# A change to a kernel

A Trainium2 kernel in raw Bass. Each change is traced through the code before it is run; then its result is given, and at the end why.

## The inputs

From the reference program:

~~~python
D_MODEL = 1024
BATCH = 1
SEQ = 1024
DEPTH = 1
CHUNK = 64
HEAD_DIM = 64
A_HEADS = 8
A_KV_HEADS = 2
A_GROUP = A_HEADS // A_KV_HEADS
A_WINDOW = 128
A_WIN_CHUNKS = A_WINDOW // CHUNK
REL_BUCKETS = 32
REL_MAX_DIST = 128
B_HEADS = 4
B_KEY_DIM = 64
B_VAL_DIM = 64
C_HEADS = 4
C_HEAD_DIM = 64
C_GROUPS = 2
C_STATE = 64
C_CONV = 4
D_HEADS = 4
D_QBLOCK = 128
N_BRANCH = 4
A_Q_W = A_HEADS * HEAD_DIM
A_KV_W = A_KV_HEADS * HEAD_DIM
B_K_W = B_HEADS * B_KEY_DIM
B_V_W = B_HEADS * B_VAL_DIM
C_INNER = C_HEADS * C_HEAD_DIM
C_BC_W = C_GROUPS * C_STATE
C_CONV_DIM = C_INNER + 2 * C_BC_W
D_W = D_HEADS * HEAD_DIM
IN_SPLITS = (A_Q_W, A_KV_W, A_KV_W, B_K_W, B_K_W, B_V_W, B_V_W, C_INNER, C_CONV_DIM, C_HEADS, D_W, D_W, D_W, D_HEADS, N_BRANCH * D_MODEL)
D_IN = sum(IN_SPLITS)
N_EXPERTS = 64
N_EXPERT_GROUPS = 8
TOPK_GROUPS = 4
TOP_K = 6
EXPERT_FF = 256
SHARED_FF = 256
ROUTED_SCALE = 2.5
MOE_BLOCK = 128
MOE_BLOCKS_PER_STEP = 8
DEEPNORM_ALPHA = (2.0 * DEPTH) ** 0.25
~~~

The reference program's inputs, by name, type and shape:

~~~text
x: float32 [1, 1024, 1024]
ln_in_g: float32 [1024]
ln_in_b: float32 [1024]
w_in: float32 [1, 1024, 7432]
a_sinks: float32 [1, 8]
rel_bias: float32 [32, 8]
b_lower_bounds: float32 [1, 256]
b_norm_w: float32 [1, 256]
c_conv_w: float32 [1, 4, 512]
c_conv_b: float32 [1, 512]
c_dt_bias: float32 [1, 4]
c_a_log: float32 [1, 4]
c_d_skip: float32 [1, 4]
c_norm_w: float32 [1, 256]
d_f_bias: float32 [1, 4]
w_br_a: float32 [1, 512, 1024]
w_br_b: float32 [1, 256, 1024]
w_br_c: float32 [1, 256, 1024]
w_br_d: float32 [1, 256, 1024]
w_out: float32 [1, 1024, 1024]
ln1_g: float32 [1, 1024]
ln1_b: float32 [1, 1024]
w_router: float32 [1, 1024, 64]
router_bias: float32 [1, 64]
w_exp_gate: float32 [1, 64, 1024, 256]
w_exp_up: float32 [1, 64, 1024, 256]
w_exp_down: float32 [1, 64, 256, 1024]
w_sh_gate: float32 [1, 1024, 256]
w_sh_up: float32 [1, 1024, 256]
w_sh_down: float32 [1, 256, 1024]
ln2_g: float32 [1, 1024]
ln2_b: float32 [1, 1024]
~~~

## The kernel

This version passes the check below. Parts that the changes do not touch are left out, as marked.

~~~python
from contextlib import ExitStack
import numpy as np
import concourse.bass as bass
from concourse import mybir
F32 = mybir.dt.float32
BF16 = mybir.dt.bfloat16
U32 = mybir.dt.uint32
I32 = mybir.dt.int32
ALU = mybir.AluOpType
ACT = mybir.ActivationFunctionType
AX = mybir.AxisListType
P = 128
D = 1024
T = 1024
KT = D // P
NT = T // P
HALF = 512
# ... lines 18 to 22 left out
NE, TOPK, GROUPS, TOPG = 64, 6, 8, 4
FF = 256
# ... lines 25 to 31 left out
GATES_B, GATES_C, GATES_D = 0, 3, 12
SPILLED = GATES_B + GATES_C + GATES_D
# ... lines 34 to 36 left out
HT0 = 0
YT0 = HT0 + KT * T
W0 = YT0 + 10 * T
SLOT = KT * 256
# ... lines 41 to 49 left out
        self.pieces, self.units = pieces, units
def bcast(ap, shape):
    return ap.to_broadcast(shape)
def setup(nc, ctx, ins):
    g = Shared()
    g.nc, g.ctx, g.ins = nc, ctx, ins
# ... lines 56 to 58 left out
    def keep(name):
        return nc.alloc_semaphore(name=name)
    def sem(name):
        stage_sems.append(keep(name))
        return stage_sems[-1]
# ... lines 64 to 67 left out
    g.sb, g.sem, g.keep, g.release = sb, sem, keep, release
    g.arena = sb("arena", [P, ARENA])
    def region(at, *dims):
        n = int(np.prod(dims))
        assert at + n <= ARENA
        names = "abcd"[:len(dims)]
        ap = g.arena[:, at:at + n]
        if len(dims) == 1:
            return ap
        kw = {c: d for c, d in zip(names, dims)}
        return ap.rearrange(f"p ({' '.join(names)}) -> p {' '.join(names)}", **kw)
    g.region = region
    g.bank = ctx.enter_context(nc.psum_tensor("banks", [P, 8, HALF], F32))
    g.hT = region(HT0, KT, T)
    g.yT = region(YT0, 10, T)
# ... lines 83 to 99 left out
    g.rows = sb("rows", [8, T])
# ... lines 101 to 108 left out
    g.index, g.list, g.flag = sb("index", [P, 4, 4], U32), sb("list", [P, 4, 2]), sb("flag", [P, 1])
# ... lines 110 to 113 left out
    g.proj_ready, g.proj_read = keep("proj_ready"), keep("proj_read")
    g.w_loaded = [keep("w_loaded0"), keep("w_loaded1")]
    return g
def plan_slots(g):
    w = g.ins["w_in"][0].rearrange("(k p) n -> p k n", p=P)
    S = []
    def slot(pieces, units):
        S.append(Slot(pieces=[(at, w[:, :, c:c + n]) for at, c, n in pieces], units=units))
    def whole(c):
        return [(0, c, 256)]
    def fm(dst, col=0, width=P):
# ... lines 125 to 149 left out
    g.S = S
# ... lines 151 to 163 left out
    g.slots_merge = len(S)
    gate_slots(g, SPILLED, KT // 2 * 4)
    g.U = [u if len(u) == 2 else (n, u) for n, s in enumerate(S) for u in s.units]
    g.first_unit = [sum(len(s.units) for s in S[:n]) for n in range(len(S) + 1)]
    g.gate_unit = [u for u, (n, unit) in enumerate(g.U) if unit[4] is None]
    g.gate_number = {u: v for v, u in enumerate(g.gate_unit)}
    g.gates = g.nc.dram_tensor("gates", [4 * SPILLED, P, HALF], F32, kind="Internal").ap()
    g.spilled = g.keep("spilled")
def gate_slots(g, first, last, whole_units=True):
    w = g.ins["w_in"][0].rearrange("(k p) n -> p k n", p=P)
    for q in range(first, last):
        jj, b = divmod(q, 4)
        c = GATE + b * D + jj * 256
        units = [("fm", i * P, P, h, None) for i in range(2) for h in range(2)] if whole_units else []
        g.S.append(Slot(pieces=[(0, w[:, :, c:c + 256])], units=units))
# ... lines 179 to 181 left out
    for at, src in g.S[n].pieces:
# ... lines 183 to 185 left out
def proj_bank(g, u, banks):
    return g.bank[:, banks[u % len(banks)], :]
def project_unit(g, pe, u, banks):
    for q in range(KT):
        project_part(g, pe, u, q, banks)
def project_part(g, pe, u, q, banks):
    n, (kind, col, width, at, _) = g.U[u]
# ... lines 193 to 196 left out
    w, bank = g.wslot[n % 2], proj_bank(g, u, banks)
    if kind == "fm":
        mm = pe.matmul(bank[0:width], w[:, q, col:col + width], g.hT[:, q, at * HALF:(at + 1) * HALF],
                       start=(q == 0), stop=(q == KT - 1))
# ... lines 201 to 210 left out
    n, (kind, col, width, at, place) = g.U[u]
    act.wait_ge(g.proj_ready, u + 1)
    bank = proj_bank(g, u, banks)
    for dst, src in place(act, at, bank if kind == "tm" else bank[0:width]):
        ins = act.activation(dst, src, ACT.Copy)
# ... lines 216 to 230 left out
def stager(g, act, first_slot, last_slot, staging):
    units = list(range(g.first_unit[first_slot], g.first_unit[last_slot]))
# ... lines 233 to 251 left out
def norm_in_and_project(g):
    nc, sem, bank = g.nc, g.sem, g.bank
# ... lines 254 to 270 left out
    banks = g.banks = (6, 7)
# ... lines 272 to 277 left out
    lbd, lb1, sig, gate, keyed, floored, logged, scanned, cleared = map(sem, (
# ... lines 279 to 283 left out
    N = len(g.block_out)
    half = slice(0, 4), slice(4, 8)
    tok = [[g.hT[:, k, h * HALF:(h + 1) * HALF] for h in range(2)] for k in half]
    t1, t2 = g.region(R2 + 4096, 4, HALF), g.region(R2 + 6144, 4, HALF)
    t3, t4 = g.region(R3 + 2056, 4, HALF), g.region(R3 + 4 * (T + 3), 4, HALF)
# ... lines 289 to 293 left out
    tsum, wsum, prod, copied, joined, crossed = (g.block_sems[n] for n in "tsum wsum prod copied joined crossed".split())
# ... lines 295 to 301 left out
    def kept(n, r):
        a, b = g.block_out[n]
        place = {0: (a, 0), 1: (a, 0), 2: (a, 1), 5: (a, 1), 4: (b, 1), 3: (b, 0), 6: (b, 0)}[r]
# ... lines 305 to 315 left out
    with nc.Block() as block:
# ... lines 317 to 355 left out
        def _(pool):
# ... lines 357 to 370 left out
            def mix_weights(n):
                loaded(pool, n)
                (a11, a12), (a21, a22) = weights(n)
                s1, s2, s4 = sums(n)
# ... lines 375 to 487 left out
        def _(dve):
# ... lines 489 to 551 left out
            def join(n):
                dve.wait_ge(prod, 7 * n + 2)
                dve.wait_ge(copied, 4 * n + 1)
                dve.tensor_tensor(kept(n, 1), kept(n, 1), block_bank(n, 1), ALU.add).then_inc(joined, 1)
                dve.wait_ge(prod, 7 * n + 4)
                dve.tensor_copy(kept(n, 3), block_bank(n, 1)).then_inc(joined, 1)
                dve.wait_ge(prod, 7 * n + 6)
                dve.wait_ge(copied, 4 * n + 2)
                dve.tensor_tensor(kept(n, 5), kept(n, 5), block_bank(n, 1), ALU.add).then_inc(joined, 1)
# ... lines 561 to 586 left out
        def _(pe):
# ... lines 588 to 614 left out
            def block_part(n, r):
                (a11, a12), (a21, a22) = weights(n)
                s1, s2, s4 = sums(n)
                third = t3 if n < 4 else t3_late
                left, right, b, alone = ((a11, tok[0][0], 0, True), (a12, tok[1][0], 1, True), (s2, t2, 0, False),
# ... lines 620 to 664 left out
def mixer(sync, gpsimd, tensor, vector, scalar):
    part = Shared()
    part.sync, part.gpsimd, part.tensor, part.vector, part.scalar = sync, gpsimd, tensor, vector, scalar
# ... lines 668 to 700 left out
def mix_a(g):
    nc, sem, bank = g.nc, g.sem, g.bank
# ... lines 703 to 707 left out
    N = NT * 4
# ... lines 709 to 725 left out
    def tensor(pe):
# ... lines 727 to 734 left out
        def turn(u):
# ... lines 736 to 765 left out
    def vector(dve):
        dve.wait_ge(masked, 6)
        def row_max(u):
            m, j = divmod(u, 4)
            p = probs[u % 4]
            if u >= 4:
                dve.wait_ge(pT_ready, u - 3)
            dve.tensor_copy(p[:, :, 256:257], sinks[:, :, j:j + 1]).then_inc(sunk, 1)
            dve.wait_ge(scores, u + 1)
            for h in range(2):
                dve.tensor_tensor_reduce(
                    out=p[:, h, HD + lo(m):256], in0=bank[:, score_bank(u, h), lo(m):WIN],
                    in1=g.biasA[:, 4 * h + j, lo(m):], scale=0.125, scalar=g.sinks[:, 4 * h + j:4 * h + j + 1],
                    op0=ALU.add, op1=ALU.max, accum_out=maxA[:, m, h, j:j + 1]).then_inc(rowmax, 1)
            dve.wait_ge(rowmax, 2 * (u + 1))
            dve.tensor_scalar(negA[:, m, :, j], maxA[:, m, :, j], -1.0, None, ALU.mult).then_inc(negmax, 1)
        def turned(u):
            m, j = divmod(u, 4)
            dve.wait_ge(pT_ready, u + 1)
            if j == 0 and m >= 2:
                dve.wait_ge(pv_done, m - 1)
            dve.tensor_copy(probsT[m % 2][:, :, :, j, :],
                            bank[:, 2, :].rearrange("p (a b n) -> p a b n", a=2, b=2)).then_inc(pT_read, 1)
        def weigh(u):
            m, j = divmod(u, 4)
            dve.wait_ge(probs_done, 2 * (u + 1))
            dve.reciprocal(sumA[:, m, :, j], sumA[:, m, :, j]).then_inc(rden, 1)
        for i in range(N + 3):
            if i < N:
                row_max(i)
            if 1 <= i < N + 1:
                weigh(i - 1)
            if i >= 3:
                turned(i - 3)
    def scalar(act):
        stage = stager(g, act, g.slots_a, g.slots_b, None)
        for u in range(N + 1):
            if u < N:
                m, j = divmod(u, 4)
                act.wait_ge(negmax, u + 1)
                act.wait_ge(sunk, u + 1)
                for h in range(2):
                    p = probs[u % 4][:, h, HD + lo(m):257]
                    act.activation(p, p, ACT.Exp, bias=negA[:, m, h, j:j + 1],
                                   accum_out=sumA[:, m, h, j:j + 1]).then_inc(probs_done, 1)
            if u:
                m, j = divmod(u - 1, 4)
                act.wait_ge(rden, u)
                for h in range(2):
                    p = probs[(u - 1) % 4][:, h, HD + lo(m):256]
                    act.activation(p, p, ACT.Copy, scale=sumA[:, m, h, j:j + 1]).then_inc(scaled, 1)
            stage(2 * u // KT)
            if u >= 9 and u % 4 == 1:
                read_yT(act, u // 4 - 2)
        for m in range(NT - 2, NT):
            read_yT(act, m)
        stage()
    return mixer(sync, None, tensor, vector, scalar)
def mix_b(g):
    nc, sem, bank = g.nc, g.sem, g.bank
    N = 2 * NT
# ... lines 827 to 829 left out
    at = WK + 2048
# ... lines 831 to 867 left out
    def gpsimd(pool):
        def subtract(u):
# ... lines 870 to 1006 left out
    def tensor(pe):
# ... lines 1008 to 1041 left out
        def outputs(u):
# ... lines 1043 to 1049 left out
            pe.matmul(out, qdec, state[:, j].rearrange("p h n -> p (h n)"), start=True, stop=True,
                      skip_group_check=True)
# ... lines 1052 to 1084 left out
def mix_c(g):
    nc, sem, bank = g.nc, g.sem, g.bank
# ... lines 1087 to 1090 left out
    at = WK
    sp_rows, dec_rows, ab = g.region(at, T)[0:8], g.rows[:], g.region(at + 1024, T)[0:8]
    keep = g.region(at + 2048, T)[0:8]
# ... lines 1094 to 1106 left out
    middle, left = g.region(R3 + HALF, HALF).bitcast(BF16)[0:8], g.region(R3 + 1027, T)[0:8]
# ... lines 1108 to 1133 left out
        pool.tensor_copy(pieces[third[0]], dec_rows).then_inc(s["split"], 1)
        pool.wait_ge(s["split"], 4)
        pool.tensor_tensor(left, dec_rows, pieces[third[0]], ALU.subtract).then_inc(s["split"], 1)
        pool.wait_ge(s["split"], 5)
        pool.tensor_copy(middle, left).then_inc(s["split"], 1)
        pool.wait_ge(s["split"], 6)
        pool.tensor_copy(pieces[third[1]], middle).then_inc(s["split"], 1)
        pool.wait_ge(s["split"], 7)
        pool.tensor_tensor(pieces[third[2]], left, middle, ALU.subtract).then_inc(s["split"], 1)
# ... lines 1143 to 1241 left out
        dve.tensor_tensor_scan(dec_rows, keep, dec_rows, 0.0, ALU.mult, ALU.add).then_inc(s["summed"], 1)
# ... lines 1243 to 1380 left out
def mix_d(g):
    nc, sem, bank = g.nc, g.sem, g.bank
    N = 2 * NT
# ... lines 1384 to 1391 left out
    first = len(g.block_out)
# ... lines 1393 to 1402 left out
    t1, t2 = g.region(R3 + 2056, 4, HALF), g.region(R2 + 3072, 4, HALF)
    t3, t4 = g.region(R2 + 5120, 4, HALF), g.region(R3 + 4 * (T + 3), 4, HALF)
# ... lines 1405 to 1438 left out
    def gpsimd(pool):
        def mix_weights(n):
            loaded(pool, n)
            (a11, a12), (a21, a22) = weights(n)
            s1, s2, s4 = mixed[n % 2]
            pool.tensor_tensor(s1, a21, a22, ALU.add).then_inc(s["wsum"], 1)
            pool.wait_ge(s["wsum"], 4 * (first + n) + 1)
            pool.tensor_tensor(a21, a11, a21, ALU.subtract).then_inc(s["wsum"], 1)
            pool.tensor_tensor(s2, s1, a11, ALU.subtract).then_inc(s["wsum"], 1)
            pool.wait_ge(s["wsum"], 4 * (first + n) + 3)
            pool.tensor_tensor(s4, a12, s2, ALU.subtract).then_inc(s["wsum"], 1)
# ... lines 1450 to 1461 left out
    def gate_part(pe, n, r, k):
        (a11, a12), (a21, a22) = weights(n)
        s1, s2, s4 = mixed[n % 2]
        left, right, b, alone = ((a11, tok[0][0], 0, True), (a12, tok[1][0], 1, True), (s2, t2, 0, False),
# ... lines 1466 to 1480 left out
        mm = pe.matmul(gate_bank(n, b), left[:, k, :], right[:, k, :], start=(alone and k == 0), stop=(k == 3),
                       skip_group_check=True)
        if k == 3:
            mm.then_inc(s["prod"], 1)
    def tensor(pe):
# ... lines 1486 to 1506 left out
        def turn(t):
# ... lines 1508 to 1519 left out
        def values(t):
# ... lines 1521 to 1524 left out
            for kt in range(i + 1):
                for e in range(2):
                    h = 2 * c + e
                    mm = pe.matmul(bank[rows_of(e), 5, 0:P], g.vD[:, kt, h * HD:(h + 1) * HD],
                                   probsT[:, e * (i + 1) + kt, :], start=(kt == 0), stop=(kt == i),
                                   skip_group_check=True)
            mm.then_inc(s["pv"], 1)
        for t in range(N):
            left = len(parts) // (N - t)
            score(t)
            fill(4, ("score", t))
            fill(4, ("weigh", t))
            turn(t)
            fill(max(left - 8 - 2 * (len(groups(t)) - 1), 2) if t + 1 < N else len(parts), ("values", t))
            values(t)
    def vector(dve):
        dve.tensor_scalar(g.rows[:], g.rows[:], -8.0, None, ALU.mult).then_inc(s["drop"], 1)
        dve.memset(floor[:], 8 * NEG).then_inc(s["drop"], 1)
        dve.tensor_tensor(t1, tok[0][1], tok[0][0], ALU.subtract).then_inc(s["tsum"], 1)
        dve.tensor_tensor(t3, tok[1][1], tok[0][1], ALU.subtract).then_inc(s["tsum"], 1)
        dve.wait_ge(s["tsum"], 6)
        dve.tensor_tensor(t2, tok[1][1], t1, ALU.subtract).then_inc(s["tsum"], 1)
        dve.wait_ge(s["tsum"], 8)
        dve.tensor_tensor(t4, tok[1][0], t2, ALU.subtract).then_inc(s["tsum"], 1)
        joined = [0]
        def join(point):
            for x in range(joined[0], done[point]):
                n, r = divmod(x, 7)
                if r in (1, 3, 5):
                    dve.wait_ge(s["prod"], 7 * first + x + 1)
                    if r == 3:
                        dve.wait_ge(g.spilled, 16 * (gate + 4 * n))
                        dve.tensor_copy(kept[3], gate_bank(n, 1)).then_inc(s["joined"], 1)
                    else:
                        dst = kept[r // 4]
                        dve.wait_ge(s["copied"], 4 * (first + n) + 1 + r // 4)
                        dve.tensor_tensor(dst, dst, gate_bank(n, 1), ALU.add).then_inc(s["joined"], 1)
            joined[0] = done[point]
        def biased(t, e):
            i, c = divmod(t, 2)
            n = (i + 1) * P
            dve.wait_ge(s["S"], 2 * t + 1 + e)
# ... lines 1567 to 1574 left out
        def weigh(t):
            dve.wait_ge(s["P"], 2 * t + 2)
            dve.reciprocal(den[:, t], den[:, t]).then_inc(s["rd"], 1)
        def turned(t):
            if t:
                dve.wait_ge(s["pv"], t)
            for k, tiles in enumerate(groups(t)):
                if k:
                    join(("turn", t, k))
                dve.wait_ge(s["pT"], first_turn[t] + k + 1)
                dve.tensor_copy(probsT[:, tiles.start:tiles.stop, :].rearrange("p a n -> p (a n)"),
                                bank[:, 4, 0:len(tiles) * P]).then_inc(s["pTr"], 1)
        join("start")
        dve.wait_ge(s["drop"], 2)
        for t in range(N):
# ... lines 1590 to 1593 left out
            join(("score", t))
            weigh(t)
            join(("weigh", t))
            turned(t)
            join(("values", t))
    def scalar(act):
        copied = [0]
        def copy(point):
            for x in range(copied[0], done[point]):
                n, r = divmod(x, 7)
                if r % 2 == 0:
                    act.wait_ge(s["prod"], 7 * first + x + 1)
                    if r == 0:
                        act.wait_ge(g.spilled, 16 * (gate + 4 * n))
                    if r == 6:
                        act.wait_ge(s["crossed"], first + n + 1)
                    act.activation(kept[r // 2], gate_bank(n, 0), ACT.Copy).then_inc(s["copied"], 1)
            copied[0] = done[point]
        copy("start")
        for t in range(N):
            i, c = divmod(t, 2)
            n = (i + 1) * P
            for e in range(2):
                act.wait_ge(s["neg"], 2 * t + 1 + e)
                act.activation(probs[e][:, 0:n], probs[e][:, 0:n], ACT.Exp, bias=neg[:, t, e:e + 1],
                               accum_out=den[:, t, e:e + 1]).then_inc(s["P"], 1)
            copy(("score", t))
            act.wait_ge(s["rd"], t + 1)
            for e in range(2):
                act.activation(probs[e][:, 0:n], probs[e][:, 0:n], ACT.Copy,
                               scale=den[:, t, e:e + 1]).then_inc(s["sc"], 1)
            copy(("values", t))
            act.wait_ge(s["pv"], t + 1)
            act.activation(g.yT[:, 8 + c, i * P:(i + 1) * P], bank[:, 5, 0:P], ACT.Copy).then_inc(s["yTr"], 1)
    return mixer(sync, gpsimd, tensor, vector, scalar)
WBR = R1
MERGED = WBR + 10 * D
WOUT = MERGED + KT * T
# ... lines 1632 to 1656 stand in the diff
            if b == 0:
                for h in range(2):
                    sp.dma_start(wbr[h * HD:(h + 1) * HD, 0:4, :], w[0][256 * h:256 * (h + 1), :].rearrange(
# ... lines 1660 to 1729 stand in the diff
LISTS = 47104
WOUT_K = 6
DELAY = 4
LAG = 3
# ... lines 1734 to 1740 stand in the diff
    base = g.base = g.region(BASE, NT, D)
    def h1T(m):
        return merged[:, :, m * P:(m + 1) * P]
    at = LISTS
    def take(*dims):
        nonlocal at
        ap = g.region(at, *dims)
        at += int(np.prod(dims))
        return ap
    g.values = take(NT * NE * 6 // 2).bitcast(BF16).rearrange("p (m e v k) -> p m e v k", m=NT, e=NE, v=2)
    g.pos = take(NT, NE)
# ... lines 1752 to 1756 left out
    wsel, exact, tok1, wsum = take(NE), take(NE), take(NT), take(8)[:, 0:1]
    assert at <= LISTS + 3328
    at = SHARED + 8704
    hid, hidT = take(FF), take(2, P)
    hot, hotg = take(TOPK, NE), take(TOPG, GROUPS)
    silu = take(FF)
    before, ones = take(P // 2).bitcast(BF16), take(P // 2).bitcast(BF16)
    assert at <= MERGED
    over, ones64, iota48 = g.over, g.ones64, g.iota48
    gidx, tidx = g.sb("gidx", [P, 8], U32), g.sb("tidx", [P, 8], U32)
    stats, mv = g.sb("stats1", [P, 2, 6]), g.sb("mv1", [P, 2])
    rstd = g.sb("rstd1", [P, 1])
    g.shift, g.iota = g.sb("shift", [P, 48]), g.sb("iota", [P, P])
    g.ovexp, g.ovn = g.sb("ovexp", [P, 48], I32), g.sb("ovn", [P, 1], I32)
    g.h1_rows = nc.dram_tensor("h1_rows", [T, D], F32, kind="Internal").ap()
    h1_stored = [sem(f"h1_stored{m}") for m in range(NT)]
# ... lines 1773 to 1779 stand in the diff
    flat2 = lambda a: bank[:, a:a + 2, :].rearrange("p b n -> p (b n)")
    up_bank = [5, 5, 5, 5, 1, 3, 1, 5]
    def mix_bank(m):
        return 6 if m == 1 else 0
    h_in = [sem(f"h_in{m}") for m in range(NT)]
    def sync(sp):
        def row(a):
            return a.rearrange("(a n) -> a n", a=1).to_broadcast([P, D])
        def keep_rows(m):
            sp.wait_ge(s["b"], m + 1)
            sp.dma_start(g.h1_rows[m * P:(m + 1) * P, :], base[:, m, :]).then_inc(h1_stored[m], 16)
        def begin_sum(m):
# ... lines 1792 to 1800 stand in the diff
        for dst, src in ((g1, row(g.ins["ln1_g"][0])), (b1, row(g.ins["ln1_b"][0])),
                         (rbias, g.ins["router_bias"][0].rearrange("(a n) -> a n", a=1).to_broadcast([P, NE])),
                         (wr, g.ins["w_router"][0].rearrange("(k p) n -> p k n", p=P))):
            sp.dma_start(dst, src).then_inc(s["wr"], 16)
        for dst, src in ((wgu[:, :, 0:FF], g.ins["w_sh_gate"][0].rearrange("(k p) n -> p k n", p=P)),
                         (wgu[:, :, FF:], g.ins["w_sh_up"][0].rearrange("(k p) n -> p k n", p=P)),
                         (wdn, g.ins["w_sh_down"][0].rearrange("(k p) n -> p k n", p=P))):
            sp.dma_start(dst, src).then_inc(s["w"], 16)
        for m in range(2, NT):
            sp.dma_start(base[:, m, :], g.h_rows[m * P:(m + 1) * P, :]).then_inc(h_in[m], 16)
# ... lines 1811 to 1814 left out
        sp.wait_ge(s["mix"], NT)
        for e in range(2):
            load_expert(g, sp, e)
        for m in range(NT - DELAY - 1, NT - 2):
            begin_sum(m)
        sp.wait_ge(s["gu"], NT)
        load_expert(g, sp, 2)
        begin_sum(NT - 2)
        sp.wait_ge(s["dn"], NT)
# ... lines 1824 to 1842 stand in the diff
            if m:
                pe.wait_ge(s["Tr"], m)
            for k in range(KT):
                mm = pe.transpose(bank[:, 2 + k // 4, (k % 4) * P:(k % 4 + 1) * P],
                                  base[:, m, k * P:(k + 1) * P], g.ident[:])
            mm.then_inc(s["T0"], 1)
        def logits(m):
            pe.wait_ge(s["Tr"], m + 1)
            if m:
                pe.wait_ge(s["lgr"], m)
            else:
                pe.wait_ge(s["wr"], 64)
            counted = m if m == NT - 1 else m + 2 - LAG
            if counted > 0:
                pe.wait_ge(s["pos"], counted)
            for k in range(KT):
                mm = pe.matmul(bank[:, 4, 0:NE], h1T(m)[:, k, :], wr[:, k, :], start=(k == 0), stop=(k == KT - 1))
            mm.then_inc(s["lg"], 1)
        def count(m):
            pe.wait_ge(s["ch"], m + 1)
            pe.wait_ge(s["lgr"], m + 2 if m < NT - 2 else m + 1)
            if m:
                pe.wait_ge(s["pos"], m)
# ... lines 1866 to 1873 left out
            mm.then_inc(s["cnt"], 1)
        def up(m):
            if m:
                pe.wait_ge(s["hid"], m)
# ... lines 1878 to 1882 left out
            mm.then_inc(s["gu"], 1)
        def turn_hidden(m):
            pe.wait_ge(s["hid"], m + 1)
            for k in range(2):
                mm = pe.transpose(bank[:, up_bank[m], k * P:(k + 1) * P], hid[:, k * P:(k + 1) * P], g.ident[:])
            mm.then_inc(s["hT"], 1)
        def down(m):
            pe.wait_ge(s["hTr"], m + 1)
            if m:
                pe.wait_ge(s["base"], m)
            for h in range(2):
                for k in range(2):
                    mm = pe.matmul(bank[:, 6 + h, :], hidT[:, k, :], wdn[:, k, h * HALF:(h + 1) * HALF],
                                   start=(k == 0), stop=(k == 1))
# ... lines 1897 to 1911 stand in the diff
                if m:
                    logits(m - 1)
                if m >= DELAY:
                    up(m - DELAY)
        logits(6)
        up(3)
        count(5)
        turn(7)
        down(2)
# ... lines 1921 to 1939 left out
        first.last_down = lambda: down(NT - 1)
    def vector(dve, select, index, turned_first):
        step = [0]
        def then(ins):
            step[0] += 1
            ins.then_inc(s["chain"], 1)
            dve.wait_ge(s["chain"], step[0])
        def norm(m):
            z = base[:, m, :]
            dve.wait_ge(s["mix"], m + 1)
            dve.wait_ge(h_in[m], 16)
            dve.scalar_tensor_tensor(out=z, in0=z, scalar=ALPHA, in1=flat2(mix_bank(m)), op0=ALU.mult,
                                     op1=ALU.add).then_inc(s["sum"], 1)
            dve.wait_ge(s["sum"], m + 1)
            for h in range(2):
                dve.bn_stats(stats[:, h, :], z[:, h * HALF:(h + 1) * HALF]).then_inc(s["st"], 1)
            dve.wait_ge(s["st"], 2 * (m + 1))
            dve.bn_aggr(mv[:], stats[:]).then_inc(s["ag"], 1)
            dve.wait_ge(s["ag"], m + 1)
            dve.tensor_scalar(rstd[:], mv[:, 1:2], LN_EPS, None, ALU.add).then_inc(s["ve"], 1)
            dve.wait_ge(s["sd"], m + 1)
            dve.reciprocal(rstd[:], rstd[:]).then_inc(s["rs"], 1)
            dve.wait_ge(s["rs"], m + 1)
            if m == 0:
                dve.wait_ge(s["wr"], 64)
            dve.scalar_tensor_tensor(out=z, in0=z, scalar=mv[:, 0:1], in1=g1,
                                     op0=ALU.subtract, op1=ALU.mult).then_inc(s["xn"], 1)
            dve.wait_ge(s["xn"], m + 1)
            dve.scalar_tensor_tensor(out=z, in0=z, scalar=rstd[:], in1=b1,
                                     op0=ALU.mult, op1=ALU.add).then_inc(s["b"], 1)
        def sum_base(m):
            dve.wait_ge(s["dn"], m + 1)
            dve.wait_ge(h1_stored[m], 16)
            dve.scalar_tensor_tensor(out=base[:, m, :], in0=base[:, m, :], scalar=ALPHA, in1=flat2(6),
                                     op0=ALU.mult, op1=ALU.add).then_inc(s["base"], 1)
        def hidden(m):
            dve.wait_ge(s["si"], m + 1)
            if m:
                dve.wait_ge(s["hT"], m)
            dve.tensor_tensor(hid, silu, bank[:, up_bank[m], FF:], ALU.mult).then_inc(s["hid"], 1)
        def choose(m):
            dve.wait_ge(s["lgr"], m + 1)
# ... lines 1982 to 1992 left out
            then(dve.tensor_scalar(pen, pen, 1.0, -NEG, ALU.subtract, ALU.mult))
# ... lines 1994 to 2002 left out
            dve.tensor_copy(chosen[:, m, :], wsel).then_inc(s["ch"], 1)
            dve.wait_ge(s["ch"], m + 1)
        def weigh(m):
            then(dve.tensor_tensor(wsel, scores[:, m, :], wsel, ALU.mult))
            then(dve.tensor_reduce(wsum, wsel, AX.X, ALU.add))
            then(dve.reciprocal(wsum, wsum))
            then(dve.tensor_scalar(wsum, wsum, ROUTED_SCALE, None, ALU.mult))
            then(dve.tensor_scalar(wsel, wsel, wsum, None, ALU.mult))
            x = wsel
            for k in range(3):
                then(dve.tensor_copy(g.values[:, m, :, 1, k], x))
                if k < 2:
                    then(dve.tensor_tensor(exact, x, g.values[:, m, :, 1, k], ALU.subtract))
                    x = exact
# ... lines 2017 to 2027 left out
            dve.tensor_scalar(g.pos[:, m, :], g.pos[:, m, :], -1.0, None, ALU.add).then_inc(s["pos"], 1)
# ... lines 2029 to 2069 left out
        first.last_sum = lambda: sum_base(NT - 1)
# ... lines 2071 to 2140 left out
    first = Shared()
    first.sync, first.tensor, first.vector, first.scalar, first.gpsimd = sync, tensor, vector, scalar, gpsimd
# ... lines 2143 to 2167 left out
def load_expert(g, sp, e, slot=None, sems=None):
    slot = e % 4 if slot is None else slot
    s = (sems or g.exp_in)[slot]
    at = RING[slot]
# ... lines 2172 to 2175 left out
def experts(g):
    nc, sem, bank = g.nc, g.sem, g.bank
    w = expert_work(g)
    joint = merge(g)
    g.gb_in = g.keep("gb_in")
    first = norm_and_route(g, w, joint)
# ... lines 2182 to 2219 left out
    with nc.Block() as block:
# ... lines 2221 to 2332 left out
                dve.tensor_copy(g.row_to[:, c % 4:c % 4 + 1], g.row[:, c % 4, :]).then_inc(s["to"], 1)
                dve.tensor_copy(g.weight[:, c % 4:c % 4 + 1], w.list[:, c % 4, 1:2]).then_inc(s["to"], 1)
# ... lines 2335 to 2341 left out
                dve.tensor_tensor(w.hid, w.silu, bank[:, 2, FF:], ALU.mult).then_inc(s["hid"], 1)
# ... lines 2343 to 2397 left out
                dve.tensor_copy(g.row_to[:, 1:2], g.row[:, 1, :]).then_inc(v["to"], 1)
                dve.tensor_copy(g.weight[:, 1:2], w.list[:, 1, 1:2]).then_inc(v["to"], 1)
# ... lines 2400 to 2409 left out
                dve.tensor_tensor(w.hid, w.silu, bank[:, 2, FF:], ALU.mult).then_inc(v["hid"], 1)
# ... lines 2411 to 2413 left out
                dve.tensor_copy(g.row_to[:, 0:1], g.row_to[:, 1:2]).then_inc(v["to"], 1)
                dve.tensor_copy(g.weight[:, 0:1], g.weight[:, 1:2]).then_inc(v["to"], 1)
# ... lines 2416 to 2458 left out
        def _(pool):
            w.bounds = g.bounds = transfer_bounds(pool)
            def gather(i, c):
                k = c % 4
                pool.wait_ge(s["idx"], val(i, c) + 1)
                if has(i, c, -4):
                    pool.wait_ge(s["xT"], val(i, c) - 3)
                rest_first = isinstance(i, int) and val(i, c) == NB
                for q in range(4):
                    gather_rows(g, pool, w, k, q).then_inc(v["gathered"] if rest_first else gathered[k], 16)
# ... lines 2469 to 2508 left out
    at = [0]
# ... lines 2510 to 2519 left out
    w.silu, w.hid, w.hidT = g.region(LISTS + 2048, FF), g.region(LISTS + 2048 + FF, FF), take(2, P)
    g.over, g.ovend, g.ones64, g.iota48 = take(NE), take(NE), take(NE), take(48)
    g.ovef, g.idle, g.ovmore = (g.region(R1 + 3072 + 48 * i, 48) for i in range(3))
    w.list, w.flag = g.list, g.flag
# ... lines 2524 to 2528 left out
def select_rows(g, dve, w, places, e):
    pos = g.pos[:, :, e:e + 1] if isinstance(e, int) else g.pos[:, :, bass.ds(e, 1)]
# ... lines 2531 to 2545 left out
    first, last = pool.alloc_register("first_row"), pool.alloc_register("last_row")
    pool.reg_mov(first, 0)
    return first, last
def gather_rows(g, pool, w, k, q):
    first, last = w.bounds
    pool.reg_add(last, first, 4 * T - 1)
    rows = g.h1_rows.rearrange("t (i n) -> (t i) n", i=4)
# ... lines 2553 to 2556 left out
    first, last = w.bounds
# ... lines 2558 to 2566 left out
        mm = pe.matmul(g.bank[:, 2, :].rearrange("p (a f) -> p a f", a=2), xT[:, k, :], wgu[:, :, k, :],
                       start=(k == 0), stop=(k == KT - 1))
# ... lines 2569 to 2572 left out
        mm = pe.transpose(g.bank[:, 3, k * P:(k + 1) * P], cols[:, k, :], g.ident[:])
# ... lines 2574 to 2583 left out
def finish(g, ended):
    sem = g.sem
    z = g.region(BASE, NT, D)
    g2, b2 = scale_rows(g)
    at = RING[0]
    xn = [g.region(at + D * i, D) for i in range(2)]
# ... lines 2590 to 2607 left out
    def vector(dve):
        def first_tile():
            dve.wait_ge(sum_in[0], 16)
            for h in range(2):
                dve.bn_stats(stats[:, h, :], z[:, 0, h * HALF:(h + 1) * HALF]).then_inc(s["st"], 1)
            dve.wait_ge(s["st"], 2)
            dve.bn_aggr(mv, stats).then_inc(s["ag"], 1)
            dve.wait_ge(s["ag"], 1)
            dve.tensor_scalar(mean[:, 0:1], mv[:, 0:1], -1.0, None, ALU.mult).then_inc(s["me"], 1)
            dve.tensor_scalar(rstd[:, 0:1], mv[:, 1:2], LN_EPS, None, ALU.add).then_inc(s["ve"], 1)
        def middle(m):
            dve.wait_ge(s["to"], m)
            dve.tensor_scalar(mean[:, m:m + 1], total[:, m:m + 1], -1.0 / D, None, ALU.mult).then_inc(s["me"], 1)
        def spread(m):
            dve.wait_ge(s["sq"], m)
            dve.tensor_scalar(rstd[:, m:m + 1], square[:, m:m + 1], 1.0 / D, LN_EPS,
                              ALU.mult, ALU.add).then_inc(s["ve"], 1)
        def gain(m):
            dve.wait_ge(s["me"], m + 1)
            if m >= 2:
                dve.wait_ge(s["b2"], m - 1)
            dve.scalar_tensor_tensor(out=xn[m % 2], in0=z[:, m, :], scalar=mean[:, m:m + 1], in1=g2,
                                     op0=ALU.add, op1=ALU.mult).then_inc(s["xn"], 1)
        def bias(m):
            dve.wait_ge(s["sd"], m + 1)
            dve.reciprocal(rstd[:, m:m + 1], rstd[:, m:m + 1]).then_inc(s["rs"], 1)
            dve.wait_ge(s["rs"], m + 1)
            dve.wait_ge(s["xn"], m + 1)
            if m >= 3:
                dve.wait_ge(out_done[m % 3], 16 * (m // 3))
            dve.scalar_tensor_tensor(out=res[m % 3], in0=xn[m % 2], scalar=rstd[:, m:m + 1], in1=b2,
                                     op0=ALU.mult, op1=ALU.add).then_inc(s["b2"], 1)
        dve.wait_ge(g.gb_in, 32)
        first_tile()
        gain(0)
        for m in range(1, NT):
            middle(m)
            bias(m - 1)
            gain(m)
            spread(m)
        bias(NT - 1)
    def scalar(act):
        def deviation(m):
            act.wait_ge(s["ve"], m + 1)
            act.activation(rstd[:, m:m + 1], rstd[:, m:m + 1], ACT.Sqrt).then_inc(s["sd"], 1)
        for m in range(1, NT):
            act.wait_ge(sum_in[m], 16)
            act.activation(scratch[0], z[:, m, :], ACT.Copy, accum_out=total[:, m:m + 1]).then_inc(s["to"], 1)
            deviation(m - 1)
            act.wait_ge(s["me"], m + 1)
            act.activation(scratch[1], z[:, m, :], ACT.Square, bias=mean[:, m:m + 1],
                           accum_out=square[:, m:m + 1]).then_inc(s["sq"], 1)
        deviation(NT - 1)
    def gpsimd(pool):
        pass
    part = Shared()
    part.sync, part.vector, part.scalar, part.gpsimd = sync, vector, scalar, gpsimd
# ... lines 2665 to 2703 left out
~~~

## The check

Each version is built for the chip and then run in the instruction-level simulator with its race detector on. The run must end, and the outputs must be finite and agree with the reference within bounds. A version can fail by a data race, a semaphore race, a deadlock, NaN or inf, wrong values, a read of memory that it has not written, or a refusal by the build. The simulator fills memory that was never written with NaN and refuses most reads of bytes that still belong to an earlier tile.

## Change 1, to the kernel above

~~~diff
--- before.py
+++ after.py
@@ -1632,25 +1632,51 @@
 def merge(g):
     nc, sem, bank = g.nc, g.sem, g.bank
     banks = (6, 7, 2, 3)
-    N, S = 16 * 4, 4 * SPILLED
-    unit = {v: g.first_unit[g.slots_merge] + v - S for v in range(S, N)}
-    order = list(range(S, N)) + list(range(0, S, 2)) + list(range(1, S, 2))
-    first_half = N - S + S // 2
+    S = 4 * SPILLED
+    dense = range(g.first_unit[g.slots_merge], g.first_unit[g.slots_merge] + 4)
+    projected = dense[-1] + 1
+    own, other = (W0 + SLOT * (n % 2) for n in (g.slots_merge, g.slots_merge + 1))
     wbr, merged = g.region(WBR, 10, D), g.region(MERGED, KT, T)
-    sig = [g.region(WOUT + KT * D + HALF * i, HALF) for i in range(3)]
+    quads = [(3, 3), (0, 3), (1, 3), (2, 3)] + [(jj, b) for b in (0, 1, 2) for jj in range(4)]
+    NP = len(quads) // 2
     tiles = [range(0, 4), range(4, 6), range(6, 8), range(8, 10)]
-    s = {n: sem("m_" + n) for n in "br sig prod sum".split()}
+    deep = [len(t) // 2 for t in tiles]
+    t_d, mix_late = (other + HALF, own + 1024) if other > own else (other, other + 3 * HALF)
+    outs_at = own if other > own else own + 1024
+    t_at = {3: t_d, 0: WOUT, 1: WOUT + 3072, 2: t_d}
+    s = {n: sem("m_" + n) for n in "tsum wsum part copied joined sig gated sum".split()}
     wbr_in = [sem(f"wbr_in{b}") for b in range(4)]
-    gate_in = [sem(f"gate_in{i}") for i in range(3)]
-    back = [0, 0, 0]
+    gate_in = [sem(f"gate_in{i}") for i in range(4)]
     wout_in = g.keep("wout_in")
+    late_in = g.keep("late_in")
     g.wout_in = wout_in
-    def product_bank(p):
-        return (4, 5, 2, 3)[p % 4]
-    def place(v):
-        q, i = divmod(v, 4)
-        jj, b = divmod(q, 4)
-        return 2 * jj + i // 2, b, i % 2
+    outs = [[g.region(LISTS + HALF * i, HALF) for i in range(3)],
+            [g.region(a, HALF) for a in (LISTS + 3 * HALF, outs_at, outs_at + HALF)]]
+    def gates(n, i):
+        at = MERGED + 2048 + 2048 * n if n < 2 else HT0 + 2048 * (n % 4)
+        return g.region(at + HALF * i, HALF)
+    def gate_block(n):
+        at = MERGED + 2048 + 2048 * n if n < 2 else HT0 + 2048 * (n % 4)
+        return g.region(at, 4, HALF)
+    def left(n):
+        jj, b = quads[n]
+        k, d = tiles[b].start, deep[b]
+        return [[wbr[:, k + e * d:k + (e + 1) * d, (2 * jj + i) * P:(2 * jj + i + 1) * P] for e in range(2)]
+                for i in range(2)]
+    def left_sums(n):
+        p, x = divmod(n, 2)
+        d = deep[quads[n][1]]
+        at = (LISTS + 2048 if p % 2 == 0 else mix_late) + 768 * x
+        return [g.region(at + d * P * i, d, P) for i in range(3)]
+    def right(b):
+        k, d = tiles[b].start, deep[b]
+        return [[g.yT[:, k + e * d:k + (e + 1) * d, h * HALF:(h + 1) * HALF] for h in range(2)] for e in range(2)]
+    def right_sums(b):
+        return [g.region(t_at[b] + deep[b] * HALF * i, deep[b], HALF) for i in range(3)]
+    def product_bank(n, c):
+        p, x = divmod(n, 2)
+        return bank[:, ((0, 1, 4, 5), (2, 3, 6, 7))[p % 2][2 * x + c], :]
+    turn = {3: 0, 0: 1, 1: 2, 2: 3}
     def sync(sp):
         for b in (3, 0, 1, 2):
             a, w = tiles[b], g.ins["w_br_" + "abcd"[b]]
@@ -1660,70 +1686,173 @@
                         "(k p) n -> p k n", p=HD)).then_inc(wbr_in[b], 16)
             else:
                 sp.dma_start(wbr[:, a.start:a.stop, :], w[0].rearrange("(k p) n -> p k n", p=P)).then_inc(wbr_in[b], 16)
-        for p, v in enumerate(order):
-            if p == 0:
-                sp.wait_ge(g.spilled, 16 * S)
-            if p == 3:
-                sp.dma_start(g.region(WOUT, WOUT_K, D), g.ins["w_out"][0].rearrange("(k p) n -> p k n", p=P)[
-                    :, 0:WOUT_K, :]).then_inc(wout_in, 16)
-            if v < S:
-                if p >= 3:
-                    sp.wait_ge(s["sum"], p - 2)
-                sp.dma_start(sig[p % 3], g.gates[v]).then_inc(gate_in[p % 3], 16)
+        sp.wait_ge(g.spilled, 16 * S)
+        rows = g.ins["w_out"][0].rearrange("(k p) n -> p k n", p=P)
+        for n in range(1, len(quads)):
+            if n == 2:
+                sp.wait_ge(g.proj_ready, projected)
+            if n >= 6:
+                sp.wait_ge(s["sum"], 8 * (n // 2 - 1))
+            q = 4 * quads[n][0] + quads[n][1]
+            sp.dma_start(gate_block(n), g.gates[4 * q:4 * q + 4].rearrange("v p n -> p v n")).then_inc(gate_in[n % 4], 16)
+        sp.wait_ge(s["part"], 14 * 6)
+        sp.dma_start(g.region(WOUT, WOUT_K, D), rows[:, 0:WOUT_K, :]).then_inc(wout_in, 16)
+        sp.wait_ge(s["sum"], 8 * (NP - 1))
+        sp.dma_start(g.region(HT0, KT - WOUT_K, D), rows[:, WOUT_K:KT, :]).then_inc(late_in, 16)
     def tensor(pe):
-        for v in order[:N - S]:
-            project_unit(g, pe, unit[v], banks)
-        for p, v in enumerate(order):
-            j, b, h = place(v)
-            pe.wait_ge(wbr_in[b], 16 if b else 32)
-            if p >= 4:
-                pe.wait_ge(s["prod"], p - 3)
+        def part(p, r, x):
+            n = 2 * p + x
+            b = quads[n][1]
+            (a11, a12), (a21, a22) = left(n)
+            s1, s2, s4 = left_sums(n)
+            (b11, b12), (b21, b22) = right(b)
+            t1, t2, t4 = right_sums(b)
+            lhs, rhs, c, alone = ((a11, b11, 0, True), (a12, b21, 1, True), (s2, t2, 0, False), (s1, t1, 1, True),
+                                  (a21, b12, 0, False), (s4, b22, 1, False), (a22, t4, 0, False))[r]
+            if r == 0:
+                pe.wait_ge(wbr_in[b], 16 if b else 32)
+                if p == 1:
+                    pe.wait_ge(g.proj_read, projected)
+                if p >= 2:
+                    pe.wait_ge(s["gated"], 8 * (p - 1))
+            if r == 2:
+                pe.wait_ge(s["copied"], 6 * p + x + 1)
+                pe.wait_ge(s["wsum"], 4 * (n + 1))
+                pe.wait_ge(s["tsum"], 4 * (turn[b] + 1))
+            if r == 3:
+                pe.wait_ge(s["joined"], 6 * p + x + 1)
+            if r == 4:
+                pe.wait_ge(s["copied"], 6 * p + 2 + x + 1)
+            if r == 5:
+                pe.wait_ge(s["copied"], 6 * p + 4 + x + 1)
+            if r == 6:
+                pe.wait_ge(s["joined"], 6 * p + 2 + x + 1)
+            for k in range(deep[b]):
+                mm = pe.matmul(product_bank(n, c), lhs[:, k, :], rhs[:, k, :], start=(alone and k == 0),
+                               stop=(k == deep[b] - 1), skip_group_check=True)
+            mm.then_inc(s["part"], 1)
+        for u in dense:
+            project_unit(g, pe, u, banks)
+        for p in range(NP):
+            for r in range(7):
+                for x in range(2):
+                    part(p, r, x)
+    def scalar(act):
+        def copy(p, e):
+            r, i = ((0, 0), (2, 1), (3, 2))[e]
+            for x in range(2):
+                n = 2 * p + x
+                act.wait_ge(s["part"], 14 * p + 2 * r + x + 1)
+                if p:
+                    act.wait_ge(s["gated"], 8 * (p - 1) + 2 * (0, 2, 1)[e] + x + 1)
+                act.activation(outs[x][i], product_bank(n, r % 2), ACT.Copy).then_inc(s["copied"], 1)
+        def sigmoid(p, i):
+            for x in range(2):
+                n = 2 * p + x
+                if n:
+                    act.wait_ge(gate_in[n % 4], 16 * ((n + 3) // 4 if n % 4 == 0 else n // 4 + 1))
+                    act.activation(gates(n, i), gates(n, i), ACT.Sigmoid).then_inc(s["sig"], 1)
+        for i, u in enumerate(dense):
+            act.wait_ge(g.proj_ready, u + 1)
+            act.activation(gates(0, i), proj_bank(g, u, banks), ACT.Sigmoid).then_inc(g.proj_read, 1)
+        for p in range(NP):
+            copy(p, 0)
+            sigmoid(p, 0)
+            copy(p, 1)
+            sigmoid(p, 3)
+            copy(p, 2)
+            sigmoid(p, 1)
+            sigmoid(p, 2)
+    def vector(dve):
+        def token_sums(b):
+            (b11, b12), (b21, b22) = right(b)
+            t1, t2, t4 = right_sums(b)
+            first = 4 * turn[b]
+            dve.tensor_tensor(t1, b12, b11, ALU.subtract).then_inc(s["tsum"], 1)
+            dve.wait_ge(s["tsum"], first + 1)
+            dve.tensor_tensor(t2, b22, t1, ALU.subtract).then_inc(s["tsum"], 1)
+            dve.tensor_tensor(b12, b22, b12, ALU.subtract).then_inc(s["tsum"], 1)
+            dve.wait_ge(s["tsum"], first + 2)
+            dve.tensor_tensor(t4, b21, t2, ALU.subtract).then_inc(s["tsum"], 1)
+        def join(p, e):
+            r, i, c = ((1, 0, 1), (4, 2, 0), (5, 1, 1))[e]
+            for x in range(2):
+                n = 2 * p + x
+                dve.wait_ge(s["part"], 14 * p + 2 * r + x + 1)
+                dve.wait_ge(s["copied"], 6 * p + 2 * (0, 2, 1)[e] + x + 1)
+                dve.tensor_tensor(outs[x][i], outs[x][i], product_bank(n, c), ALU.add).then_inc(s["joined"], 1)
+        def weigh(p, e):
+            i, out = ((0, 0), (3, 2), (1, 1), (2, None))[e]
+            for x in range(2):
+                n = 2 * p + x
+                if n:
+                    dve.wait_ge(s["sig"], sigs(p, e, x))
+                else:
+                    dve.wait_ge(g.proj_read, projected)
+                if e < 3:
+                    dve.wait_ge(s["joined"], 6 * p + 2 * e + x + 1)
+                else:
+                    dve.wait_ge(s["part"], 14 * p + 12 + x + 1)
+                other_side = outs[x][out] if e < 3 else product_bank(n, 0)
+                dve.tensor_tensor(gates(n, i), gates(n, i), other_side, ALU.mult).then_inc(s["gated"], 1)
+        for b in (3, 0, 1):
+            token_sums(b)
+        for p in range(NP):
+            join(p, 0)
+            weigh(p, 0)
             if p == 2:
-                pe.wait_ge(g.proj_read, part.projected)
-            for k in tiles[b]:
-                mm = pe.matmul(bank[:, product_bank(p), :], wbr[:, k, j * P:(j + 1) * P],
-                               g.yT[:, k, h * HALF:(h + 1) * HALF],
-                               start=(k == tiles[b][0]), stop=(k == tiles[b][-1]))
-            mm.then_inc(s["br"], 1)
-    def scalar(act):
-        act.wait_ge(g.spilled, 16 * S)
-        for p, v in enumerate(order):
-            if v < S:
-                back[p % 3] += 1
-                act.wait_ge(gate_in[p % 3], 16 * back[p % 3])
-                act.activation(sig[p % 3], sig[p % 3], ACT.Sigmoid).then_inc(s["sig"], 1)
-            else:
-                u = unit[v]
-                act.wait_ge(g.proj_ready, u + 1)
-                if p >= 3:
-                    act.wait_ge(s["sum"], p - 2)
-                act.activation(sig[p % 3], proj_bank(g, u, banks), ACT.Sigmoid).then_inc(g.proj_read, 1)
-    def vector(dve):
-        read = 0
-        for p, v in enumerate(order):
-            if v < S:
-                read += 1
-                dve.wait_ge(s["sig"], read)
-            else:
-                dve.wait_ge(g.proj_read, unit[v] + 1)
-            dve.wait_ge(s["br"], p + 1)
-            dve.tensor_tensor(sig[p % 3], sig[p % 3], bank[:, product_bank(p), :], ALU.mult).then_inc(s["prod"], 1)
+                dve.wait_ge(s["part"], 28)
+                token_sums(2)
+            join(p, 1)
+            weigh(p, 1)
+            join(p, 2)
+            weigh(p, 2)
+            weigh(p, 3)
+    def sigs(p, e, x):
+        return e + 1 if p == 0 else 4 + 8 * (p - 1) + 2 * e + x + 1
     def gpsimd(pool):
-        begun = set()
+        def weight_sums(n):
+            (a11, a12), (a21, a22) = left(n)
+            s1, s2, s4 = left_sums(n)
+            pool.wait_ge(wbr_in[quads[n][1]], 16 if quads[n][1] else 32)
+            if n // 2 >= 2:
+                pool.wait_ge(s["part"], 14 * (n // 2 - 2) + 12)
+            pool.tensor_tensor(s1, a21, a22, ALU.add).then_inc(s["wsum"], 1)
+            pool.wait_ge(s["wsum"], 4 * n + 1)
+            pool.tensor_tensor(a21, a11, a21, ALU.subtract).then_inc(s["wsum"], 1)
+            pool.tensor_tensor(s2, s1, a11, ALU.subtract).then_inc(s["wsum"], 1)
+            pool.wait_ge(s["wsum"], 4 * n + 3)
+            pool.tensor_tensor(s4, a12, s2, ALU.subtract).then_inc(s["wsum"], 1)
+        def gather(p, e):
+            for x in range(2):
+                n = 2 * p + x
+                jj, b = quads[n]
+                i = (0, 3, 1, 2)[e]
+                dst = merged[:, 2 * jj + i // 2, (i % 2) * HALF:(i % 2 + 1) * HALF]
+                pool.wait_ge(s["gated"], 8 * p + 2 * e + x + 1)
+                if b == 3:
+                    pool.tensor_copy(dst, gates(n, i)).then_inc(s["sum"], 1)
+                else:
+                    pool.wait_ge(s["sum"], 8 * (p - 2) + 2 * e + x + 1)
+                    pool.tensor_tensor(dst, dst, gates(n, i), ALU.add).then_inc(s["sum"], 1)
         pool.wait_ge(g.spilled, 16 * S)
-        for p, v in enumerate(order):
-            j, b, h = place(v)
-            pool.wait_ge(s["prod"], p + 1)
-            dst = merged[:, j, h * HALF:(h + 1) * HALF]
-            if (j, h) not in begun:
-                begun.add((j, h))
-                pool.tensor_copy(dst, sig[p % 3]).then_inc(s["sum"], 1)
-            else:
-                pool.wait_ge(s["sum"], p)
-                pool.tensor_tensor(dst, dst, sig[p % 3], ALU.add).then_inc(s["sum"], 1)
+        weight_sums(0)
+        weight_sums(1)
+        pool.wait_ge(g.proj_ready, projected)
+        weight_sums(2)
+        weight_sums(3)
+        for p in range(NP):
+            gather(p, 0)
+            if 1 <= p < NP - 1:
+                weight_sums(2 * p + 2)
+            gather(p, 1)
+            if 1 <= p < NP - 1:
+                weight_sums(2 * p + 3)
+            gather(p, 2)
+            gather(p, 3)
     part = mixer(sync, gpsimd, tensor, vector, scalar)
-    part.summed, part.units, part.first_half = s["sum"], N, first_half
-    part.projected = unit[N - 1] + 1
+    part.summed, part.units, part.first_half = s["sum"], 8 * NP, 8 * (NP - 1)
+    part.late_in = late_in
     return part
 BASE = YT0
 SHARED = R1
@@ -1734,7 +1863,7 @@
 def norm_and_route(g, w, joint):
     nc, sem, bank = g.nc, g.sem, g.bank
     merged = g.region(MERGED, KT, T)
-    wout = [g.region(WOUT + D * k, D) if k < WOUT_K else g.region(W0 + D * (k - WOUT_K), D) for k in range(KT)]
+    wout = [g.region(WOUT + D * k, D) if k < WOUT_K else g.region(HT0 + D * (k - WOUT_K), D) for k in range(KT)]
     wgu, wdn = g.region(SHARED, KT, 512), g.region(SHARED + 4096, 2, D)
     wr = g.region(SHARED + 6144, KT, NE)
     g1, b1 = g.region(SHARED + 6656, D), g.region(SHARED + 7680, D)
@@ -1773,7 +1902,7 @@
     g.sums = nc.dram_tensor("sums", [T, D], F32, kind="Internal").ap()
     g.sums_begun = sem("sums_begun")
     s = {n: sem("o_" + n) for n in (
-        "w wout wr sum mix st ag ve sd rs xn b T0 Tr lg lgr gu si hid hT hTr dn base iota chain ch cnt pos "
+        "w wr sum mix st ag ve sd rs xn b T0 Tr lg lgr gu si hid hT hTr dn base iota chain ch cnt pos "
         "made even late clear").split()}
     g.shared_done, g.shared_base = s["dn"], s["base"]
     g.exp_in = [g.keep(f"exp_in{i}") for i in range(4)]
@@ -1792,9 +1921,6 @@
             sp.wait_ge(s["base"], m + 1)
             sp.dma_start(g.sums[m * P:(m + 1) * P, :], base[:, m, :]).then_inc(g.sums_begun, 16)
         joint.sync(sp)
-        sp.wait_ge(g.proj_ready, joint.projected)
-        for k in range(WOUT_K, KT):
-            sp.dma_start(wout[k], g.ins["w_out"][0][k * P:(k + 1) * P, :]).then_inc(s["wout"], 16)
         sp.wait_ge(joint.summed, joint.units)
         for m in range(2):
             sp.dma_start(base[:, m, :], g.h_rows[m * P:(m + 1) * P, :]).then_inc(h_in[m], 16)
@@ -1824,19 +1950,17 @@
         load_expert(g, sp, 3)
         begin_sum(NT - 1)
     def tensor(pe, lists):
-        def mix(m, h):
+        def mix(m, h, k_range=range(KT)):
             if m >= 2:
                 pe.wait_ge(s["sum"], m)
             if h == 0 and m == 0:
-                pe.wait_ge(joint.summed, joint.first_half)
-            if h == 0 and m == 1:
-                pe.wait_ge(joint.summed, joint.units)
-            for k in range(KT):
+                pe.wait_ge(joint.summed, joint.first_half if k_range.start == 0 else joint.units)
+            for k in k_range:
                 if m == 0 and h == 0 and k == WOUT_K:
-                    pe.wait_ge(s["wout"], 16 * (KT - WOUT_K))
+                    pe.wait_ge(joint.late_in, 16)
                 mm = pe.matmul(bank[:, mix_bank(m) + h, :], merged[:, k, m * P:(m + 1) * P], wout[k][:, h * HALF:(h + 1) * HALF],
                                start=(k == 0), stop=(k == KT - 1))
-            if h == 1:
+            if h == 1 and k == KT - 1:
                 mm.then_inc(s["mix"], 1)
         def turn(m):
             pe.wait_ge(s["b"], m + 1)
@@ -1897,15 +2021,19 @@
             mm.then_inc(s["dn"], 1)
         joint.tensor(pe)
         pe.wait_ge(g.wout_in, 16)
+        for k in (range(0, KT // 2), range(KT // 2, KT)):
+            for h in range(2):
+                mix(0, h, k)
         for m in range(NT):
-            mix(m, 0)
+            if m:
+                mix(m, 0)
             if m > DELAY:
                 turn_hidden(m - DELAY - 1)
             if m >= LAG:
                 count(m - LAG)
             if m:
                 turn(m - 1)
-            mix(m, 1)
+                mix(m, 1)
             if m < NT - 1:
                 if m > DELAY:
                     down(m - DELAY - 1)
~~~

### Trace

1. Hunks, in order.
- `merge` setup: four dense units; `quads` of 16 in 8 pairs; sums in the W slots, WOUT and LISTS; gates in MERGED and HT0; semaphores tsum, wsum, part, copied, joined, sig, gated, sum, four `gate_in`, `late_in`.
- `merge` engines: seven products per quad; PE, ACT, DVE and Pool rewritten; ACT's wait on `g.spilled` goes.
- `norm_and_route`: `wout[6:8]` moves from W0 to HT0; semaphore `wout` and its DMAs go; `mix` takes a k range; `mix(0, ...)` runs in two halves.

2. Is the seven-product algebra right? Even bank: r0 a11·b11, r2 adds s2·t2, r4 adds (a11−a21)·(b22−b12), r6 adds a22·(b21−t2). With t2 = b22−b12+b11 this ends as C21. Odd bank: r1 a12·b21; r3 restarts with s1·t1; r5 adds s4·b22. `outs[0]` = r0+r1 = C11. `outs[2]` = r3 plus the even bank after r4 = C22. `outs[1]` = the even bank after r2 plus the odd bank after r5 = C12. `weigh` pairs gates 0, 3, 1, 2 with C11, C22, C12, C21, and gate i lands at row 2jj+i//2, half i%2. All four agree.

3. Does PE overwrite a bank too early? Part number is 14p+2r+x+1. For p=0, x=0: r2 waits copied 1, r3 joined 1, r4 copied 3, r5 copied 5, r6 joined 3. ACT copies in order r0, r2, r3, two each, so these name the right reads. Pair 2 waits gated 8, all of pair 0; pair 7 waits 48, pair 5's end. Pair 1 takes banks 2, 3, 6, 7 after `pe.wait_ge(g.proj_read, projected)`. r2 has start=False over bits r0 set, so it adds; r3 has start=True. ACT and DVE reads of one bank are split by copied and part. Each DVE add or multiply has at most one PSUM input. No collision.

4. ACT overwriting `outs`: at p=1 the waits are gated 1, 5, 3 for x=0. DVE weighs index 0, then 2, then 1, numbers 1, 3, 5. They match. Sig counts: pair 0 gives one per e (only n=1), `sigs` = e+1; pair 1 starts at 4+1. Last is 4+48+6+2 = 60 = 15·4. Match.

5. Gate DMAs: `gate_in[0]` is first used by n=4, waited 16·(7//4)=16; n=8 gives 32, n=12 gives 48. `gate_in[2]`: n=2 is 16, n=6 is 32. n=2 enters HT0+4096 after `proj_ready` reaches `projected`, so hT is no longer read. n=6 reuses it after sum 16, the end of pair 1; n=14 after sum 48, past pair 5. Two loads on one semaphore never overlap.

6. Token sums: b=3 writes `t_d` in the other W slot, which the dense slot does not use. SPILLED = 15, so one dense slot exists. `own`/`other` give disjoint ranges in both parities: `outs_at` 1024 words, `mix_late` 1536, `t_d` 1536, together 4096. `token_sums(2)` reuses `t_d` after part 28, the last b=3 product. b12 is rewritten only after t1 is complete, and PE reads it at r4, after tsum. The b=0 sums need 3072 words of WOUT, b=1 the next 1536.

7. Weight sums: for n=4, s1 waits part 12, past r5 of both x in pair 0. `mix_late` is first written after Pool's wait on `proj_ready`. With d=2 the even area ends at LISTS+3584 = 50688. The left-out R1 hides the old end at WOUT+9728, but LISTS equal to WOUT+6144 would make the two ends the same. R1 is left out, so that stays unproved.

8. Does Pool's add wait for the right earlier write? At p=2, x=0, jj=0, the earlier write was pair 0, x=1: number 2e+2, while the wait is 2e+1. For x=1, jj=1 the earlier write was 8+2e+1 and the wait 2e+2. Both waits are short. Each core works on its own 16 partitions, as the Trainium skill's GPSIMD page states, and the operands keep their partitions. Moreover `weight_sums(5)`, between `gather(1,1)` and `gather(1,2)`, waits on its own later increment, so `gather(1,0)` is finished; `weight_sums(6)` after `gather(2,0)` does this for the rest. Pair 3 comes later still. From p=4 the repeat distance is exactly two pairs with equal x. The short waits are covered.

9. Gates 0 and 1 lie in merged rows 2 to 5, which pair 1 overwrites. `gather(1,0)` follows `gather(0,3)`, which waited gated 8, so DVE is done. The remaining reader is Pool itself, eight instructions earlier on the same partitions, and each core processes its share in sequence. Pair 0 writes rows 0, 1, 6, 7, clear of both gate blocks.

10. Can the chain deadlock? PE pair 2 r2 needs wsum 20, behind `gather(1,0)`, which needs only pair 1's r1. `weight_sums(5)` needs `gather(1,1)`, fed by pair 1's r4. Gate load n=6 needs sum 16, from pair 1. `token_sums(2)` needs part 28, and PE reaches that without it. Pair 7 r2 needs wsum 64, issued in Pool's p=6. No cycle.

11. WOUT is loaded after part 84, so t(0) and t(1) are read out. HT0..2048 is loaded after sum 56, so gates 12 are read. `mix(0, h, range(0,4))` reads rows 0 to 3, finished at sum 56 (pair 6 is jj 0 and 1); the second half waits 64 and `late_in` at k=6. Banks 0, 1 are free, since sum 56 implies gated 56; banks 6, 7 are used at m=1, after 64. `mix` increments once per m.

12. Is removing ACT's and DVE's order after the spill DMAs safe? DVE writes WOUT and ACT writes MERGED+2048 and LISTS before `g.spilled` completes by any wait of their own. `kept` of `mix_d`, and whether its block waits for the last spill, are left out. Pool still waits before LISTS+2048, the former sig area under that layout, which is where the old ACT wait applied. Open, not a finding.

13. `wout[6:8]` at HT0 stays live until the last `mix`. Ring loads 0 and 1 wait mix NT. Where `take` in `expert_work` places `g.ones64` and `g.iota48` is left out, as is any other use of `joint.projected`. Open.

14. Weighing: no printed line shows a fault. The riskiest visible access is the read-modify-write of merged at pair 2, closed by the wsum waits of `weight_sums(5)`. The residual risk is a race from step 12 or 13. The forecast is a pass.

Verdict before the run: it passes the check (chance of passing: 66 in 100).

### Result

The version failed with a semaphore race.

~~~text
SemaphoreRace: Activation (I-10619) waits for semaphore $120 gate_in1 >= 16, which can be met by SP (I-6672) (incremented it to 16) and also by SP (I-6677) (incremented it to 32): on hardware the wait may pass after either.
~~~

## Trying a fix

The message concerns `gate_in1`: Activation waits for 16, SP I-6672 brings it to 16 and SP I-6677 to 32. In `merge`, `n % 4` gives semaphore 1 to loads n=1, 5, 9 and 13. ACT waits 16 for n=1, but the change guards loads by `sum` only from n=6. Loads 1 to 5 can therefore be in flight together; the `proj_ready` wait at n=2 orders neither load 1's completion nor ACT's wait. On this semaphore load 5 must follow that wait, or load 1's completion. Starting the guard at n=5 gives `8 * (5 // 2 - 1)` = 8, all of pair 0, whose n=1 gathers need all four sigmoids. This keeps the existing pacing rule. The other reuses are covered: n=6, 7 wait 16; n=8, 9 wait 24; later repeats likewise follow their predecessor's pair.

~~~diff
--- before.py
+++ after.py
@@ -1692,5 +1692,5 @@
             if n == 2:
                 sp.wait_ge(g.proj_ready, projected)
-            if n >= 6:
+            if n >= 5:
                 sp.wait_ge(s["sum"], 8 * (n // 2 - 1))
             q = 4 * quads[n][0] + quads[n][1]
~~~

Sum 8 follows every pair 0 gather, hence DVE's multiplies and ACT's four waits on `gate_in1`, so the increment to 32 comes later. Pair 0 needs no load beyond n=1, and n=5 is first used in pair 2, so no cycle arises. Counts and space stay unchanged. The remaining risk is a hidden data race from ACT and DVE no longer waiting for `g.spilled`, since the placement of `kept` is left out; a pass is more likely. Chance of passing: 72 in 100.

The patched version failed with a data race.

~~~text
RaceCondition: Single-core race (core 0)
WRITE(arena) without proper synchronization with prior op READ(arena) which is Pool instruction #258, but this WRITE is only synchronized with Pool instructions through #256.
Prior Instruction I-11252 :  PL TensorCopy wait:S[m_gated]>=1 out=[dt.float32@arena_set+38912:[[50712, 128], [1, 512]]] in=[dt.float32@arena_set+34816:[[50712, 128], [1, 512]]]  update:S[m_sum]++1
Current Instruction I-11268 :  PL TensorCopy wait:S[m_gated]>=9 out=[dt.float32@arena_set+34816:[[50712, 128], [1, 512]]] in=[dt.float32@arena_set+4096:[[50712, 128], [1, 512]]]  update:S[m_sum]++1
~~~

### A second try, on top of the first

The `gate_in1` fault is gone, and a second one that it hid now shows. The prior op, I-11252, is Pool's `gather(0, 0)` for n=0, reading `gates(0, 0)` at 34816. The current op, I-11268, is `gather(1, 0)` for n=2, writing merged row 2, half 0, at the same address. Its only wait is `gated` 9, DVE's count; Pool's own clock stands at #256 from the last `wsum` wait, below #258. Step 9 trusted queue order here. For x=1, n=3 likewise writes over `gates(1, i)`. Each such read has sum number 2e+x+1. A wait for `8 * (p - 1) + 2 * e + x + 1` from p=1 on supplies it. It also replaces the later waits, which step 8 found short, with counts that reach every earlier write of the same rows.

~~~diff
--- before.py
+++ after.py
@@ -1831,8 +1831,9 @@
                 dst = merged[:, 2 * jj + i // 2, (i % 2) * HALF:(i % 2 + 1) * HALF]
                 pool.wait_ge(s["gated"], 8 * p + 2 * e + x + 1)
+                if p:
+                    pool.wait_ge(s["sum"], 8 * (p - 1) + 2 * e + x + 1)
                 if b == 3:
                     pool.tensor_copy(dst, gates(n, i)).then_inc(s["sum"], 1)
                 else:
-                    pool.wait_ge(s["sum"], 8 * (p - 2) + 2 * e + x + 1)
                     pool.tensor_tensor(dst, dst, gates(n, i), ALU.add).then_inc(s["sum"], 1)
         pool.wait_ge(g.spilled, 16 * S)
~~~

Each gather at p>=1 waits for the sum increment eight gathers back, already earlier in Pool's queue, so it cannot deadlock. At p=1 that is exactly the gate read being overwritten; from p=2 it is past the needed write. No count or space changes. Races at the handover into `norm_and_route`, where placements are left out, may still be hidden, so a pass is likely but not certain. Chance of passing: 70 in 100.

The patched version passed the check.

The run confirms that both waits together pass the check; the patched version was not run on a chip. They cure both faults but over-order: from pair 2 Pool waits for the gather eight places back, a later one than the rows need, and n=5's load gives up its overlap with pair 0. In "the later waits, which step 8 found short", step 8 had found only pair 2's short. Pair 3's at x=0 was short too, by one count (8+2e+1 against 8+2e+2), and the `wsum` waits covered it; those from p=4 were exact.

## Why change 1 failed

The checker's rule for the first fault: an increment that a wait did not count must be ordered after that wait, or after the increments it counted. The old SP loop kept it with `if p >= 3:` and `sp.wait_ge(s["sum"], p - 2)` before each reuse. The Trainium skill's DMA page gives the hardware side. Engines add their ones separately, so early ones of load 5 can fill the count while part of load 1 is missing. ACT would then apply Sigmoid to stale bytes of `gates(1, i)`. A chip could thus be harmed (not run).

The rule for the second: the checker wants a wait or an explicit drain that shows a Pool read finished before a later Pool write of the same bytes; queue order is not enough for it. The old gates lay in `sig`, outside `merged`, so gathers never wrote over a gate. By the skill's GPSIMD page a core starts its next instruction after finishing its share. Both copies cover the same partitions, so no harm to a chip is shown from this one.

The trace in hindsight. Step 5 went wrong. It counted `gate_in[0]` (n=4, 8, 12) and `gate_in[2]` (n=2, 6, 14), then closed with "Two loads on one semaphore never overlap" for all four. `gate_in[1]` was never listed. Listing the SP loop for n=1 to 5 would have shown it.

The other three do hold: n=6 and n=7 wait for sum 16, after pair 1 with n=2 and n=3, and n=8 waits for sum 24, after pair 2 with n=4.

Step 9 found the second place, Pool's own earlier read, and closed it by queue order, which the checker does not accept between these two copies. Step 8 had asked for a wait at pair 2 and found one in `wsum`; the same question at pair 1 finds none between `gather(0, 0)` and `gather(1, 0)`.

Step 14's "no printed line shows a fault" was false: the lines that decide both faults are printed. It ranked the merged accumulation at pair 2 as the riskiest access and passed over the shared DMA semaphores and pair 1.

To carry over. Where DMAs rotate over a few semaphores, list every index of each semaphore and find, for each consecutive pair, what orders the second's increments after the wait that counts the first, or after the first's completion. Check the warm-up trips before the throttling wait begins. Where a buffer is laid inside another, also find the wait that shows the last read finished before the overwrite; this checker asks for it between these two Pool copies too.
